# A change to a kernel

A Trainium2 kernel in raw Bass. Each change is traced through the code before it is run; then its result is given, and at the end why.

## The inputs

From the reference program:

~~~python
D_MODEL = 1024
BATCH = 1
SEQ = 1024
DEPTH = 1
DEC_BATCH = 8
DEC_SEQ = 4
PAST_LEN = 8192
PAGE_SIZE = 128
SSM_D_INNER = 1536
SSM_HEAD_DIM = 64
SSM_HEADS = SSM_D_INNER // SSM_HEAD_DIM
SSM_GROUPS = 4
SSM_HEADS_PER_GROUP = SSM_HEADS // SSM_GROUPS
SSM_STATE = 128
SSM_CONV = 4
SSM_CHUNK = 128
SSM_CONV_DIM = SSM_D_INNER + 2 * SSM_GROUPS * SSM_STATE
GM_WIDTH = 512
GM_GROUPS = 4
GM_GROUP_DIM = GM_WIDTH // GM_GROUPS
GM_CHUNK = 128
IN_DIM = SSM_D_INNER + SSM_CONV_DIM + SSM_HEADS + 2 * GM_WIDTH
MEM_LEN = 256
MEM_HEADS = 4
MEM_HEAD_DIM = D_MODEL // MEM_HEADS
MOE_GROUPS = 4
MOE_EXPERTS_PER_GROUP = 4
MOE_EXPERTS = MOE_GROUPS * MOE_EXPERTS_PER_GROUP
MOE_TOP_K = 2
MOE_D_FF = 512
MOE_BLOCK = 128
NORM_EPS = 1e-6
kernel_name = 'hybrid_ssd_gmlp_hmoe_decode_step'
~~~

The reference program's inputs, by name, type and shape:

~~~text
x_prompt: float32 [1, 1024, 1024]
x_sample: float32 [8, 4, 1024]
mem_prompt: float32 [1, 256, 1024]
state_ssm: float32 [1, 8, 24, 64, 128]
state_conv: float32 [1, 8, 3, 2560]
cache_mem_k: float32 [1, 8, 256, 4, 256]
cache_mem_v: float32 [1, 8, 256, 4, 256]
norm_mix: float32 [1, 1024]
w_in: float32 [1, 1024, 5144]
conv_w: float32 [1, 4, 2560]
conv_b: float32 [1, 2560]
dt_bias: float32 [1, 24]
a_log: float32 [1, 24]
d_skip: float32 [1, 24]
ssm_norm: float32 [1, 1536]
w_a_proj: float32 [1, 1536, 1024]
gm_ln_g: float32 [1, 512]
gm_ln_b: float32 [1, 512]
gm_ws: float32 [1, 4, 128, 128]
gm_bs: float32 [1, 4, 128]
w_b_proj: float32 [1, 512, 1024]
w_gate: float32 [1, 1024, 2048]
b_gate: float32 [1, 2048]
w_out: float32 [1, 1024, 1024]
norm_mem: float32 [1, 1024]
norm_memkv: float32 [1, 1024]
w_mem_q: float32 [1, 1024, 1024]
w_mem_k: float32 [1, 1024, 1024]
w_mem_v: float32 [1, 1024, 1024]
w_mem_o: float32 [1, 1024, 1024]
norm_ffn: float32 [1, 1024]
w_router_group: float32 [1, 1024, 4]
b_router_group: float32 [1, 4]
w_router_expert: float32 [1, 1024, 16]
b_router_expert: float32 [1, 4, 4]
w_expert_gate: float32 [1, 16, 1024, 512]
w_expert_up: float32 [1, 16, 1024, 512]
w_expert_down: float32 [1, 16, 512, 1024]
norm_final: float32 [1024]
~~~

## The kernel

This version passes the check below. Parts that the changes do not touch are left out, as marked.

~~~python
from contextlib import ExitStack
import numpy as np
import concourse.bass as bass
import concourse.mybir as mybir
from concourse.alu_op_type import AluOpType as ALU
ACT = mybir.ActivationFunctionType
AX = mybir.AxisListType.X
# ... lines 8 to 13 stand in the diff
SEQ = 1024
NB, LS = 8, 4
NS = NB * LS
T = SEQ + NS
NC = SEQ // P
NT = NC + 1
TP = NT * P
DK = D // P
H, HD, G, R, N = 24, 64, 4, 6, 128
DI = H * HD
GW = R * HD
CONV = 4
CD = DI + 2 * G * N
CF = CD // P
XF = DI // P
GM = 512
GMF = GM // P
ML, MH, MD = 256, 4, 256
MT = ML // P
NG, EPG = 4, 4
NE = NG * EPG
FF = 512
FK = FF // P
EPS = 1e-6
COL_XBC, COL_DT = DI, DI + CD
COL_U = COL_DT + H
# ... lines 40 to 46 stand in the diff
class Chain:
    def __init__(self, eng, sem, base=0):
        self.eng, self.sem, self.base, self.n = eng, sem, base, 0
    def done(self, ins):
        self.n += 1
        ins.then_inc(self.sem, 1)
        self.eng.wait_ge(self.sem, self.base + self.n)
def mid(ap, n):
    return ap.unsqueeze(1).to_broadcast([ap.shape[0], n, ap.shape[1]])
def last(ap, n):
    return ap.unsqueeze(2).to_broadcast([ap.shape[0], ap.shape[1], n])
# ... lines 58 to 60 left out
        self.ctx = ExitStack()
        self.names, self.sems, self.n_out = [], [], 0
    def sb(self, name, shape, dt=F32, ctx=None):
        if name in self.names:
            name = f"{name}_{len(self.names)}"
        self.names.append(name)
        return (ctx or self.ctx).enter_context(self.nc.sbuf_tensor(name, list(shape), dt))
# ... lines 68 to 70 left out
    def sem(self, name):
        s = self.nc.alloc_semaphore(name)
        self.sems.append(s)
        return s
# ... lines 75 to 81 left out
def stage_constants(g):
    nc, d = g.nc, g.d
    ps = g.psum
    with ExitStack() as ctx:
# ... lines 86 to 114 left out
        def _(pool):
# ... lines 116 to 122 left out
            one, sq = g.ones, [[1, P]]
# ... lines 124 to 137 left out
        def _(pe):
# ... lines 139 to 142 left out
            for f in range(CF):
                tr = nc.tensor.transpose(ps[:, 2, f * 3 * NB:(f + 1) * 3 * NB], sc[:, f * P:(f + 1) * P],
# ... lines 145 to 159 left out
def stage_norm(g, tag, x, gain, dst, tiles, x_dram=None, rows_dram=None):
    nc, ps = g.nc, g.psum
    RING = 3
# ... lines 163 to 170 left out
        s_x = g.sem(tag + "_x_loaded")
# ... lines 172 to 248 left out
    half = per_group // 2
    for s in range(2):
        for dst, src in src_of(0, s):
# ... lines 252 to 259 left out
    nc, ps, hT = g.nc, g.psum, g.R2T
# ... lines 261 to 272 left out
        s_w = [g.sem(f"r_w_loaded{i}") for i in range(2)]
# ... lines 274 to 281 left out
        s_v = g.sem("r_v_chain")
# ... lines 283 to 413 left out
CB_W = CB_S + NB * CB_B
CB_OUT = CB_W - (CONV - 1)
def stage_turned(g):
    nc, ps, hT = g.nc, g.psum, g.R2T
# ... lines 418 to 421 left out
        cb = g.sb("t_conv_in", [P, 2, CB_W], ctx=ctx)
# ... lines 423 to 426 left out
        s_w = [g.sem(f"t_w_loaded{i}") for i in range(2)]
# ... lines 428 to 432 left out
        s_c = g.sem("t_conv_chain")
# ... lines 434 to 442 left out
        first = 2 * T // P
# ... lines 444 to 550 left out
def stage_gmlp(g):
    nc, ps, d = g.nc, g.psum, g.d
    with ExitStack() as ctx:
# ... lines 554 to 556 left out
        sg = g.sb("g_s", [P, 2, G, P], ctx=ctx)
        s_w = g.sem("g_w_loaded")
# ... lines 559 to 564 left out
        s_u = g.sem("g_gated")
        block = ctx.enter_context(nc.Block("gmlp"))
        @block.sync
        def _(sp):
            sp.dma_start(wr[:], d["gm_ws"][0].rearrange("g t s -> t g s")).then_inc(s_w, 16)
            sp.wait_ge(s_z, 1)
            with nc.allow_non_contiguous_dma(reason="4 x 4 corners"):
                for b in range(NB):
                    for gg in range(G):
                        src = d["gm_ws"][0, gg, 0:LS, 0:LS].rearrange("t s -> s t")
# ... lines 575 to 579 left out
        def _(pe):
            pe.wait_ge(s_w, 16)
            for gg in range(G):
                tr = nc.tensor.transpose(ps[:, 0, gg * P:(gg + 1) * P], wr[:, gg, :], g.ident[:])
# ... lines 584 to 598 left out
        def _(dve):
# ... lines 600 to 603 left out
            nc.vector.tensor_tensor(ws[:], ws[:], mid(g.btri[:], G), ALU.mult).then_inc(s_wT, 1)
            for c in range(NT):
# ... lines 606 to 608 left out
                src = ps[:, b, 0:G * n].rearrange("p (g t) -> p g t", t=n)
                if c < NC:
                    nc.vector.tensor_tensor(s, src, g.bs[:], ALU.add).then_inc(s_sb, 1)
                else:
                    for gg in range(G):
                        op = nc.vector.tensor_tensor(s[:, gg, :].rearrange("p (b j) -> p b j", j=LS),
                                                     src[:, gg, :].rearrange("p (b j) -> p b j", j=LS),
                                                     mid(g.bs[:, gg, 0:LS], NB), ALU.add)
# ... lines 617 to 619 left out
                nc.vector.tensor_tensor(u, u, s, ALU.mult).then_inc(s_u, 1)
def stage_ssd(g):
    nc, ps = g.nc, g.psum
    XW = R * HD
    TX, YO, RB, YD, ST, YT = 0, 1, 3, 5, 6, 7
# ... lines 625 to 633 stand in the diff
        xdd = g.sb("s_xdd", [P, 2, XW], ctx=ctx)
        xsk = g.sb("s_xskip", [P, 2, XW], ctx=ctx)
        cbm = g.sb("s_cb", [P, 2, P], ctx=ctx)
        att = g.sb("s_att", [P, 2, R, P], ctx=ctx)
# ... lines 638 to 641 left out
        h = g.sb("s_h", [P, G, XW], ctx=ctx)
# ... lines 643 to 650 left out
        s_xdt, s_cbm, s_att, s_y1, s_y2, s_h = (g.sem("s_" + x) for x in (
# ... lines 652 to 655 left out
        s_ht, s_ho = g.sem("s_h_turned"), g.sem("s_h_rows_ready")
# ... lines 657 to 663 left out
        def _(sp):
            def load(c, gg):
                x = g.x_scr[c].rearrange("p f t -> p f t")
                sp.dma_start(xin[:, gg, 0:3, :], x[:, 3 * gg:3 * gg + 3, :]).then_inc(s_in[gg], 16)
                sp.dma_start(xin[:, gg, 3:5, :], x[:, XF + gg:CF:G, :]).then_inc(s_in[gg], 16)
# ... lines 669 to 683 left out
        def _(pe):
            pe.wait_ge(s_dtc, 1)
            def front(c, gg):
                n, q = c * 4 + gg, gg % 2
                xb = xin[:, gg]
                pe.wait_ge(s_in[gg], c * 32 + 32)
                pe.wait_ge(s_xr, n)
                for j in range(4):
                    tr = nc.tensor.transpose(ps[:, TX, j * P:(j + 1) * P], xb[:, j, :], g.ident[:])
# ... lines 693 to 704 left out
            def turn(c, gg):
                n, q = c * 4 + gg, gg % 2
                pe.wait_ge(s_yn, n + 3)
                pe.wait_ge(s_ye, n)
                for j in range(3):
                    tr = nc.tensor.transpose(ps[:, YT, j * P:(j + 1) * P], yn[:, q, j * P:(j + 1) * P], g.ident[:])
                tr.then_inc(s_yt, 1)
# ... lines 712 to 739 left out
            for j in range(XF):
                tr = nc.tensor.transpose(ps[:, j // 4, (j % 4) * P:(j % 4 + 1) * P],
# ... lines 742 to 836 left out
        def _(pool):
# ... lines 838 to 853 left out
            def back(c, gg):
# ... lines 855 to 858 left out
                nc.gpsimd.tensor_tensor(yz[:, q, :], y[:, q, :], xsk[:, q, :], ALU.add).then_inc(s_y3, 1)
                pool.wait_ge(s_y3, n + 1)
                pool.wait_ge(s_zin[gg], c * 16 + 16)
                nc.gpsimd.tensor_tensor(yz[:, q, :], yz[:, q, :], zin[:, gg, :], ALU.mult).then_inc(s_yz, 1)
                pool.wait_ge(s_ss, n + 1)
                nc.gpsimd.tensor_tensor(ss[:, q:q + 1], ss[:, q:q + 1], g.eps[:, 0:1], ALU.add).then_inc(s_ms, 1)
# ... lines 865 to 883 left out
def stage_ssd_sample(g):
    nc, ps, c = g.nc, g.psum, NC
    XW = R * HD
    gain = VEC["ssm_norm"]
    h_in = g.d["state_ssm"][0].rearrange("b h p n -> b (h p) n")
    with ExitStack() as ctx:
        xr = g.sb("q_rows", [NS, CD - G * N], ctx=ctx)
        xdt = g.sb("q_xdt", [NS, DI], ctx=ctx)
# ... lines 892 to 901 stand in the diff
        et = g.sb("q_etot", [P, XF, NB], ctx=ctx)
        y = g.sb("q_y", [NS, DI], ctx=ctx)
        yd = g.sb("q_ydiag", [NS, DI], ctx=ctx)
        ss = g.sb("q_ss", [NS, G], ctx=ctx)
# ... lines 906 to 908 left out
        s_p = g.sem("q_products")
        s_a = g.sem("q_act")
        s_v = g.sem("q_vector")
        s_g = g.sem("q_pool")
        s_ht = g.sem("q_h_turned")
        s_hc = g.sem("q_hT_ready")
# ... lines 915 to 925 left out
        def _(sp):
            for s in range(2):
                sp.dma_start(h0[:, s], h_in[s].rearrange("(j p) n -> p j n", p=P)).then_inc(s_h0[s], 16)
            sp.wait_ge(s_v, 5)
            sp.wait_ge(s_g, 1)
            sp.dma_start(zin, g.z_scr[c][0:NS, :]).then_inc(s_z, 16)
            def store(n, s):
                sp.wait_ge(s_hn, n + 1)
                sp.dma_start(g.out["ssm_s"][n].rearrange("(j p) n -> p j n", p=P), h0[:, s]).then_inc(s_ho[s], 16)
# ... lines 935 to 945 left out
        def _(pe):
# ... lines 947 to 951 left out
            for h in range(H):
                at = h * NS
# ... lines 954 to 963 left out
            for h in range(H):
                at = h * HD
# ... lines 966 to 969 left out
            with pe.Fori(0, NB // 2) as i:
                for s in range(2):
# ... lines 972 to 974 left out
                    for j in range(XF):
                        tr = nc.tensor.transpose(ps[:, j // 4, (j % 4) * P:(j % 4 + 1) * P], h0[:, s, j, :], g.ident[:])
# ... lines 977 to 990 left out
            for f in range(XF):
                tr = nc.tensor.transpose(ps[:, 0, f * NS:(f + 1) * NS], y[:, f * P:(f + 1) * P], g.ident[0:NS, 0:NS])
# ... lines 993 to 1089 left out
def stage_merge(g):
    nc, ps, d, hT, mT = g.nc, g.psum, g.d, g.R2T, g.R1T
    GA, GB, WA, WB = 0, DK, 2 * DK, 2 * DK + XF
    KT = WB + GMF
    wg = d["w_gate"][0].rearrange("(k p) n -> p k n", p=P)
# ... lines 1095 to 1098 left out
        sg = g.sb("m_gate", [P, 2, T], ctx=ctx)
        tb = g.sb("m_b", [P, T], ctx=ctx)
        s_w = [g.sem(f"m_w_loaded{i}") for i in range(2)]
# ... lines 1102 to 1169 left out
    nc, ps = g.nc, g.psum
# ... lines 1171 to 1173 left out
        s_w = [g.sem(f"{tag}_w_loaded{i}") for i in range(2)]
        s_x = g.sem(tag + "_x_loaded")
# ... lines 1176 to 1214 left out
    nc, ps, d = g.nc, g.psum, g.d
# ... lines 1216 to 1220 left out
        s_w = [g.sem(f"k_w_loaded{i}") for i in range(2)]
# ... lines 1222 to 1267 left out
    nc, ps = g.nc, g.psum
# ... lines 1269 to 1271 left out
        s_w = [g.sem(f"u_w_loaded{i}") for i in range(2)]
# ... lines 1273 to 1289 left out
def stage_attention(g, qT, kT, vr, oT):
    nc, ps = g.nc, g.psum
    S, PT, O = 0, 2, 4
# ... lines 1293 to 1297 left out
        nb = g.sb("b_nbias", [P, 2], ctx=ctx)
        sm = g.sb("b_sum", [P, 2], ctx=ctx)
        ri = g.sb("b_rsum", [P, 2], ctx=ctx)
        s_q, s_s, s_mx, s_nb, s_e, s_ri, s_pn, s_pt, s_pc, s_o, s_oc = (g.sem("b_" + x) for x in (
            "q_kept", "scores", "max", "nbias", "exp", "rsum", "p_normed", "p_turned", "pT_ready",
            "values", "o_written"))
# ... lines 1304 to 1326 left out
            def turn(c, h):
                n, q = c * 4 + h, h % 2
                pe.wait_ge(s_pn, n + 1)
                pe.wait_ge(s_pc, n + 1)
                for t in range(MT):
                    tr = nc.tensor.transpose(ps[:, PT + q, t * P:(t + 1) * P], pr[:, q, t * P:(t + 1) * P], g.ident[:])
                tr.then_inc(s_pt, 1)
# ... lines 1334 to 1414 left out
def stage_attention_sample(g, qT, oT):
    nc, ps, d = g.nc, g.psum, g.d
    k_in = d["cache_mem_k"][0].rearrange("b m h e -> b m (h e)")
    v_in = d["cache_mem_v"][0].rearrange("b m h e -> b m (h e)")
    KT, S, PT, O = 0, 4, 5, 6
    with ExitStack() as ctx:
# ... lines 1421 to 1427 left out
        s_v = [g.sem(f"d_v_loaded{i}") for i in range(2)]
        s_tr, s_ka, s_kv, s_s, s_mx, s_nb, s_e, s_ri, s_pn, s_pt, s_pc, s_o, s_oc = (g.sem("d_" + x) for x in (
# ... lines 1430 to 1433 left out
        def _(sp):
            def load(ring, src, s, sem):
                sp.dma_start(ring[:, s], src.rearrange("(t p) n -> p t n", p=P)).then_inc(sem, 16)
# ... lines 1437 to 1446 left out
        def _(pe):
            with pe.Fori(0, NB // 2) as i:
                for s in range(2):
# ... lines 1450 to 1453 left out
                    for k in range(DK):
                        for t in range(MT):
                            at = (k % 2) * ML + t * P
                            tr = nc.tensor.transpose(ps[:, KT + k // 2, at:at + P], kr[:, s, t, k * P:(k + 1) * P],
# ... lines 1458 to 1469 left out
                    for t in range(MT):
                        tr = nc.tensor.transpose(ps[:, PT, t * P:(t + 1) * P], pr[:, t * P:(t + 1) * P], g.ident[:])
# ... lines 1472 to 1493 left out
        def _(dve):
            with dve.Fori(0, NB) as n:
# ... lines 1496 to 1508 left out
                dve.wait_ge(s_o, n)
                nc.vector.tensor_copy(pT[:].rearrange("p t l -> p (t l)"), ps[:, PT, 0:ML]).then_inc(s_pc, 1)
                dve.wait_ge(s_o, n + 1)
                nc.vector.tensor_copy(oT[:, :, bass.ds(n * LS + SEQ, LS)],
                                      ps[:, O, 0:DK * NS].rearrange("p (k t) -> p k t", t=NS)[:, :, bass.ds(n * LS, LS)]
                                      ).then_inc(s_oc, 1)
def stage_router(g, hT, m):
    nc, ps, d = g.nc, g.psum, g.d
    NR = NG + NE
    with ExitStack() as ctx:
# ... lines 1519 to 1527 left out
        M = g.sb("o_picks", [P, 3, NT, NE], ctx=ctx)
        run = g.sb("o_before", [P, NT + 1, NE], ctx=ctx)
        pos = g.sb("o_pos", [P, NT, NE], ctx=ctx)
        cnt = g.sb("o_counts", [P, NE], ctx=ctx)
        nbk = g.sb("o_blocks", [P, NE], ctx=ctx)
        ends = g.sb("o_ends", [P, NE], ctx=ctx)
        base = g.sb("o_base", [P, NE], ctx=ctx)
        thr = g.sb("o_thresholds", [P, NT], ctx=ctx)
# ... lines 1536 to 1551 stand in the diff
        def _(sp):
            with nc.allow_non_contiguous_dma(reason="20 columns of the routers"):
                sp.dma_start(wr[:, :, 0:NG], d["w_router_group"][0].rearrange("(k p) n -> p k n", p=P)).then_inc(s_w, 16)
# ... lines 1555 to 1562 stand in the diff
            nc.gpsimd.iota(tok[:], [[P, NT]], 0, 1)
# ... lines 1564 to 1571 stand in the diff
            nc.gpsimd.memset(run[:, 0, :], 0.0).then_inc(s_c, 1)
            pool.wait_ge(s_c, 2)
            nc.gpsimd.memset(valid[0:NS, NC:NT], 1.0)
            nc.gpsimd.affine_select(low[:], low[:], [[1, NE], [-1, NE]], ALU.is_ge, 0.0, 0, 0).then_inc(s_c2, 1)
            pool.wait_ge(s_done, 1)
            pool.wait_ge(s_tz, 16)
            for c in range(NT):
                n = P if c < NC else NS
                for k in range(2):
                    nc.gpsimd.indirect_dma_start(
                        out=g.tok_scr, out_offset=bass.IndirectOffsetOnAxis(ap=m.slot[0:n, k, c:c + 1], axis=0),
                        in_=tok[0:n, c:c + 1], in_offset=None).then_inc(s_sc, 16)
            pool.wait_ge(s_sc, 16 * 2 * NT)
        @block.tensor
        def _(pe):
            pe.wait_ge(s_w, 64)
# ... lines 1588 to 1591 left out
            mm.then_inc(s_lg, 1)
            pe.wait_ge(s_p, 1)
# ... lines 1594 to 1596 left out
            nc.tensor.matmul(ps[:, 2, 0:NE], g.ones[:], run[:, NT, :], start=True, stop=True).then_inc(s_lg, 1)
        @block.scalar
        def _(act):
            act.wait_ge(s_x, 1)
            nc.scalar.activation(t4[:], t4[:], ACT.Exp).then_inc(s_x, 1)
            act.wait_ge(s_x, 3)
            nc.scalar.activation(sc[:, 0, :], sc[:, 0, :], ACT.Exp).then_inc(s_x, 1)
        @block.vector
        def _(dve):
            ch = Chain(dve, s_v)
            tt, ts = nc.vector.tensor_tensor, nc.vector.tensor_scalar
# ... lines 1608 to 1621 left out
            tt(t4[:], gl, tile4(mx[:, 0, :]), ALU.subtract).then_inc(s_v, 1)
            dve.wait_ge(s_v, ch.n)
            nc.vector.tensor_copy(sc[:, 1, :], mx[:, 0, :]).then_inc(s_x, 1)
# ... lines 1625 to 1630 left out
            dve.wait_ge(s_x, 2)
# ... lines 1632 to 1637 left out
            tt(sc[:, 0, :], mx[:, 2, :], mx[:, 1, :], ALU.subtract).then_inc(s_x, 1)
            dve.wait_ge(s_x, 4)
# ... lines 1640 to 1644 left out
            for k in range(2):
                ch.done(tt(M[:, k].rearrange("p c (g e) -> p c g e", e=EPG),
                           oh[:, 0].unsqueeze(3).to_broadcast([P, NT, NG, EPG]),
                           oh[:, 1 + k].unsqueeze(2).to_broadcast([P, NT, NG, EPG]), ALU.mult))
            ch.done(tt(M[:, 2], M[:, 0], M[:, 1], ALU.add))
            for c in range(NT):
                ch.done(tt(run[:, c + 1, :], run[:, c, :], M[:, 2, c, :], ALU.add))
            nc.vector.tensor_copy(pos[:, 0, 0:1], run[:, NT, 0:1]).then_inc(s_p, 1)
            dve.wait_ge(s_lg, 2)
# ... lines 1654 to 1659 stand in the diff
            ch.done(ts(base[:], base[:], float(P), None, ALU.mult))
            ch.done(tt(pos[:], ps[:, 1, 0:NT * NE].rearrange("p (c e) -> p c e", e=NE), mid(base[:], NT), ALU.add))
            for k in range(2):
# ... lines 1663 to 1821 stand in the diff
    with ExitStack() as ctx:
        a = g.sb("f_first", [P, RING, D], ctx=ctx)
        b = g.sb("f_second", [P, RING, D], ctx=ctx)
        y = g.sb("f_y", [P, RING, D], ctx=ctx)
        junk = g.sb("f_junk", [P, D], ctx=ctx)
        gf = g.sb("f_gain", [P, D], ctx=ctx)
        ss = g.sb("f_ss", [P, NT], ctx=ctx)
        s_g = g.sem("f_gain_loaded")
        s_l = [g.sem(f"f_gathered{i}") for i in range(RING)]
        s_a, s_x, s_ss, s_ms, s_rs, s_y = (g.sem("f_" + x_) for x_ in (
            "first_added", "x_ready", "squares", "mean", "rstd", "y_ready"))
        s_o = [g.sem(f"f_stored{i}") for i in range(RING)]
# ... lines 1834 to 1837 left out
        def _(sp):
            sp.dma_start(gf[:], g.flat["norm_final"].partition_broadcast(P)).then_inc(s_g, 16)
            for c in range(NT):
                sp.wait_ge(s_y, c + 1)
                dst = g.out["y_p"][c * P:(c + 1) * P, :] if c < NC else g.out["y_s"]
                sp.dma_start(dst, y[0:rows(c), c % RING, :]).then_inc(s_o[c % RING], 16)
            for q in range(RING):
                sp.wait_ge(s_o[q], 16 * (NT // RING))
        @block.gpsimd
        def _(pool):
            def gather(c):
                n, q = rows(c), c % RING
                for k, dst in enumerate((a, b)):
                    nc.gpsimd.indirect_dma_start(
                        out=dst[0:n, q, :], out_offset=None, in_=g.moe_scr,
                        in_offset=bass.IndirectOffsetOnAxis(ap=m.slot[0:n, k, c:c + 1], axis=0)).then_inc(s_l[q], 16)
# ... lines 1854 to 1864 left out
        def _(act):
            for c in range(NT):
                n = rows(c)
                act.wait_ge(s_x, c + 1)
# ... lines 1869 to 1871 left out
        def _(dve):
            def add(c):
# ... lines 1874 to 1876 left out
                nc.vector.scalar_tensor_tensor(xc, a[0:n, q, :], m.wt[0:n, 0, c:c + 1], xc, ALU.mult, ALU.add).then_inc(s_a, 1)
                dve.wait_ge(s_a, c + 1)
                nc.vector.scalar_tensor_tensor(xc, b[0:n, q, :], m.wt[0:n, 1, c:c + 1], xc, ALU.mult, ALU.add).then_inc(s_x, 1)
            dve.wait_ge(s_g, 16)
            add(0)
            for c in range(NT):
                n, q = rows(c), c % RING
                if c + 1 < NT:
                    add(c + 1)
                dve.wait_ge(s_rs, c + 1)
                if c >= RING:
                    dve.wait_ge(s_o[q], 16 * (c // RING))
                nc.vector.scalar_tensor_tensor(y[0:n, q, :], x[0:n, c, :], ss[0:n, c:c + 1], gf[0:n, :],
                                               ALU.mult, ALU.mult).then_inc(s_y, 1)
class Tables:
# ... lines 1892 to 1899 stand in the diff
    for n in ("conv_w", "conv_b", "norm_mix", "norm_mem", "norm_memkv", "norm_ffn", "b_gate", "ssm_norm",
              "dt_bias", "d_skip", "gm_ln_g", "gm_ln_b", "gm_bs", "b_router_group", "b_router_expert", "norm_final"):
        a = d[n]
        names = " ".join("abcd"[:len(a.shape)])
        flat[n] = a.rearrange(f"{names} -> ({names})") if len(a.shape) > 1 else a
    g.flat = flat
    g.x_scr = nc.dram_tensor("x_scr", [NC, P, CF, P], F32, kind="Internal").ap()
# ... lines 1907 to 1912 stand in the diff
        g.ident = g.sb("ident", [P, P])
        g.ones = g.sb("ones", [P, P])
        g.tri = g.sb("tri", [P, P])
        g.stri = g.sb("stri", [P, P])
        g.same = g.sb("same", [NS, NS])
        g.btri = g.sb("btri", [NS, NS])
        g.colmask = g.sb("colmask", [P, NB, NS])
        g.rowmask = g.sb("rowmask", [NS, NB])
        g.mhalf = g.sb("mhalf", [P, 16])
        g.eps = g.sb("eps", [P, 1])
# ... lines 1923 to 1937 stand in the diff
            g.aneg = g.sb("aneg", [P, H], ctx=mix)
            g.dt = g.sb("dt", [P, NT, H], ctx=mix)
            g.dta = g.sb("dta", [P, NT, H], ctx=mix)
            g.acs = g.sb("acs", [P, NT, H], ctx=mix)
# ... lines 1942 to 1975 left out
        with ExitStack() as at:
# ... lines 1977 to 1988 left out
            stage_attention_sample(g, qT, g.R1T)
        stage_add_rows(g, "w_mem_o", g.R1T, d["w_mem_o"][0], g.R2)
# ... lines 1991 to 1993 left out
        with ExitStack() as mo:
            m = Tables(g, mo)
            with ExitStack() as gr:
# ... lines 1997 to 2002 stand in the diff
            stage_experts(g, m)
            stage_final(g, g.R2, m)
def stage_row_gain(g, row):
    nc = g.nc
    s = g.sem("ffn_gain_loaded")
    with nc.Block("row_gain") as block:
        @block.sync
        def _(sp):
            sp.dma_start(row[:], g.flat["norm_ffn"].partition_broadcast(P)).then_inc(s, 16)
# ... lines 2012 to 2037 left out
~~~

## The check

Each version is built for the chip and then run in the instruction-level simulator with its race detector on. The run must end, and the outputs must be finite and agree with the reference within bounds. A version can fail by a data race, a semaphore race, a deadlock, NaN or inf, wrong values, a read of memory that it has not written, or a refusal by the build. The simulator fills memory that was never written with NaN and refuses most reads of bytes that still belong to an earlier tile.

## Change 1, to the kernel above

~~~diff
--- before.py
+++ after.py
@@ -8,6 +8,7 @@
 F32 = mybir.dt.float32
 I32 = mybir.dt.int32
 U32 = mybir.dt.uint32
+F32R = mybir.dt.float32r
 P = 128
 BANK = 512
 D = 1024
@@ -40,7 +41,6 @@
 COL_V = COL_U + GM
 SLAB = T // 3
 NBLK = (2 * T + P - 1) // P + NE
-NBLK += NBLK % 2
 NSLOT = NBLK * P
 SCALE = MD ** -0.5
 BIG = 1.0e30
@@ -625,9 +625,9 @@
     gain = VEC["ssm_norm"]
     STEPS = NC * G
     with ExitStack() as ctx:
-        xin = g.big1[:, 0:G * 5 * P].rearrange("p (g f t) -> p g f t", g=G, t=P)
-        zin = g.big1[:, CD:CD + DI].rearrange("p (g w) -> p g w", g=G)
-        ho = g.big1[:, CD + DI:CD + 2 * DI].rearrange("p (f n) -> p f n", n=N)
+        xin = g.big[:, 0:G * 5 * P].rearrange("p (g f t) -> p g f t", g=G, t=P)
+        zin = g.big[:, CD:CD + DI].rearrange("p (g w) -> p g w", g=G)
+        ho = g.big[:, CD + DI:CD + 2 * DI].rearrange("p (f n) -> p f n", n=N)
         dtc = g.sb("s_dta", [P, 2, H], ctx=ctx)
         xrb = g.sb("s_xrow", [P, 2, XW + P], ctx=ctx)
         xdt = g.sb("s_xdt", [P, 2, XW], ctx=ctx)
@@ -892,10 +892,10 @@
         xdd = g.sb("q_xdd", [NS, DI], ctx=ctx)
         xsk = g.sb("q_xskip", [NS, DI], ctx=ctx)
         zin = xr[:, 0:DI]
-        bm = g.big1[0:NS, 0:NB * G * N].rearrange("p (b n) -> p b n", b=NB)
+        bm = g.big[0:NS, 0:NB * G * N].rearrange("p (b n) -> p b n", b=NB)
         H0 = NB * G * N
-        h0 = g.big1[:, H0:H0 + 2 * DI].rearrange("p (s f n) -> p s f n", s=2, n=N)
-        hT = g.big1[:, H0 + 2 * DI:H0 + 3 * DI]
+        h0 = g.big[:, H0:H0 + 2 * DI].rearrange("p (s f n) -> p s f n", s=2, n=N)
+        hT = g.big[:, H0 + 2 * DI:H0 + 3 * DI]
         cm = g.sb("q_c_masked", [P, 2, G, NS], ctx=ctx)
         cbm = g.sb("q_cb", [NS, G, NS], ctx=ctx)
         att = g.sb("q_att", [NS, H, NS], ctx=ctx)
@@ -1536,16 +1536,12 @@
         prio = g.sb("o_priority", [P, 4], ctx=ctx)
         low = g.sb("o_lower", [P, NE, NE], ctx=ctx)
         c9 = g.sb("o_c9", [P, NE, NT], ctx=ctx)
-        bid = g.sb("o_block_ids", [P, NBLK], ctx=ctx)
-        cb = g.sb("o_cb", [P, NBLK, NE], ctx=ctx)
-        be = g.sb("o_block_expert", [P, NBLK], ctx=ctx)
-        half = g.sb("o_even", [P, NBLK // 2], ctx=ctx)
         valid = g.sb("o_valid", [P, NT], ctx=ctx)
         dst = g.sb("o_dest", [P, 2, NT], ctx=ctx)
         tok = g.sb("o_tokens", [P, NT], U32, ctx=ctx)
         zt = g.sb("o_zero", [P, NSLOT // P + 1], U32, ctx=ctx)
-        s_w, s_c, s_c2, s_lg, s_v, s_x, s_p, s_tz, s_sc, s_done = (g.sem("o_" + x) for x in (
-            "w_loaded", "constants", "constants2", "logits", "vector", "exp", "prefix", "table_zeroed",
+        s_res, s_w, s_c, s_c2, s_lg, s_v, s_x, s_p, s_tz, s_sc, s_done = (g.sem("o_" + x) for x in (
+            "residual_stored", "w_loaded", "constants", "constants2", "logits", "vector", "exp", "prefix", "table_zeroed",
             "scattered", "tables"))
         block = ctx.enter_context(nc.Block("router"))
         @block.sync
@@ -1555,8 +1551,16 @@
                 sp.dma_start(wr[:, :, NG:NR], d["w_router_expert"][0].rearrange("(k p) n -> p k n", p=P)).then_inc(s_w, 16)
             sp.dma_start(rb[:, 0:NG], g.flat["b_router_group"].partition_broadcast(P)).then_inc(s_w, 16)
             sp.dma_start(rb[:, NG:NR], g.flat["b_router_expert"].partition_broadcast(P)).then_inc(s_w, 16)
+            for ap, dst in g.residual(g.R2):
+                sp.dma_start(dst, ap).then_inc(s_res, 16)
             sp.wait_ge(s_c, 1)
             sp.dma_start(g.tok_scr.rearrange("(p b) o -> p (b o)", p=P), zt[:]).then_inc(s_tz, 16)
+            sp.wait_ge(s_lg, 1)
+            for p in range(GU):
+                g.load_piece(sp, 0, p)
+            sp.wait_ge(s_res, 32)
+            for p in range(GU, PIECES):
+                g.load_piece(sp, 0, p)
         @block.gpsimd
         def _(pool):
             nc.gpsimd.memset(zt[:], 0).then_inc(s_c, 1)
@@ -1564,8 +1568,6 @@
             it = dict(allow_small_or_imprecise_dtypes=True)
             nc.gpsimd.iota(thr[:], [[P, NT]], 0, 0, **it)
             nc.gpsimd.iota(prio[:], [[-1, 4]], 4, 0, **it)
-            nc.gpsimd.iota(bid[:], [[1, NBLK]], 0, 0, **it)
-            nc.gpsimd.iota(half[:], [[2, NBLK // 2]], 0, 0, **it)
             nc.gpsimd.memset(low[:], 1.0)
             nc.gpsimd.memset(valid[:, 0:NC], 1.0)
             nc.gpsimd.memset(valid[:, NC:NT], 0.0)
@@ -1654,6 +1656,7 @@
             ch.done(nc.vector.tensor_copy(cnt[:], ps[:, 2, 0:NE]))
             ch.done(tt(c9[:], last(cnt[:], NT), mid(thr[:], NE), ALU.is_gt))
             ch.done(nc.vector.tensor_reduce(nbk[:], c9[:], AX, ALU.add))
+            ch.done(ts(nbk[:], nbk[:], 1.0, None, ALU.max))
             ch.done(tt(low[:], low[:], mid(nbk[:], NE), ALU.mult))
             ch.done(nc.vector.tensor_reduce(ends[:], low[:], AX, ALU.add))
             ch.done(tt(base[:], ends[:], nbk[:], ALU.subtract))
@@ -1663,159 +1666,284 @@
                 ch.done(tt(t16[:], pos[:], M[:, k], ALU.mult))
                 ch.done(nc.vector.tensor_reduce(dst[:, k, :], t16[:], AX, ALU.add))
             ch.done(nc.vector.tensor_copy(m.slot[:], dst[:]))
-            ch.done(tt(cb[:], mid(ends[:], NBLK), last(bid[:], NE), ALU.is_le))
-            ch.done(nc.vector.tensor_reduce(be[:], cb[:], AX, ALU.add))
-            ch.done(ts(be[:], be[:], float(NE - 1), None, ALU.min))
-            ch.done(nc.vector.tensor_copy(m.bexp[:], be[:]))
-            ch.done(ts(half[:], half[:], ends[:, NE - 1:NE], None, ALU.is_lt))
-            ch.done(nc.vector.tensor_reduce(be[:, 0:1], half[:], AX, ALU.add))
-            nc.vector.tensor_copy(m.pairs[:], be[:, 0:1]).then_inc(s_done, 1)
+            ch.done(ts(base[:], base[:], 1.0 / P, None, ALU.mult))
+            ch.done(nc.vector.tensor_copy(m.start[:], base[:]))
+            ch.done(ts(nbk[:], nbk[:], -1.0, None, ALU.add))
+            nc.vector.tensor_copy(m.more[:], nbk[:]).then_inc(s_done, 1)
+PC = DK * FF // 2
+PIECES = 6
+GU = 4
+DW = PIECES - GU
+def place_pieces(g):
+    d = g.d
+    weights = [d[n][0].rearrange("e (k p) n -> e p k n", p=P)
+               for n in ("w_expert_gate", "w_expert_up", "w_expert_down")]
+    g.pieces = g.big[:, 0:PIECES * PC].rearrange("p (q n) -> p q n", n=PC)
+    g.s_piece = [g.sem(f"e_piece_loaded{i}") for i in range(PIECES)]
+    def load_piece(sp, e, p):
+        half, kt = p % 2, (DK, DK, FK)[p // 2] // 2
+        src = weights[p // 2][e][:, half * kt:(half + 1) * kt, :]
+        sp.dma_start(g.pieces[:, p, :].rearrange("p (k n) -> p k n", k=kt), src).then_inc(g.s_piece[p], 16)
+    g.load_piece = load_piece
 def stage_experts(g, m):
     nc, ps, d = g.nc, g.psum, g.d
     X, GA, UP, HT, DN = 0, 2, 3, 4, 5
-    weg = d["w_expert_gate"][0].rearrange("e (k p) n -> e p k n", p=P)
-    weu = d["w_expert_up"][0].rearrange("e (k p) n -> e p k n", p=P)
-    wed = d["w_expert_down"][0].rearrange("e (k p) n -> e p k n", p=P)
     out_v = g.moe_scr.rearrange("(b p) n -> b p n", p=P)
     with ExitStack() as ctx:
-        wg = g.sb("e_wg", [P, 2, DK, FF], ctx=ctx)
-        wu = g.sb("e_wu", [P, 2, DK, FF], ctx=ctx)
-        wd = g.sb("e_wd", [P, 2, FK, D], ctx=ctx)
+        raw, s_w = g.pieces, g.s_piece
+        wh = g.sb("e_w_high", [P, PIECES, PC], F32R, ctx=ctx)
+        wl = g.sb("e_w_low", [P, PIECES, PC], F32R, ctx=ctx)
         tab = g.sb("e_table", [P, NBLK + 1], U32, ctx=ctx)
-        idx = g.sb("e_idx", [P, 2, 1], U32, ctx=ctx)
-        xb = g.sb("e_x", [P, 2, D], ctx=ctx)
-        xT = g.sb("e_xT", [P, 2, DK, P], ctx=ctx)
+        idx = g.sb("e_idx", [P, 1], U32, ctx=ctx)
+        xb = g.sb("e_x", [P, D], ctx=ctx)
+        xh = g.sb("e_xT_high", [P, DK, P], F32R, ctx=ctx)
+        xl = g.sb("e_xT_low", [P, DK, P], F32R, ctx=ctx)
         sg = g.sb("e_silu", [P, FF], ctx=ctx)
         hh = g.sb("e_h", [P, FF], ctx=ctx)
-        hT = g.sb("e_hT", [P, FK, P], ctx=ctx)
-        ob = g.sb("e_out", [P, 2, D], ctx=ctx)
+        hth = g.sb("e_hT_high", [P, FK, P], F32R, ctx=ctx)
+        htl = g.sb("e_hT_low", [P, FK, P], F32R, ctx=ctx)
+        ob = g.sb("e_out", [P, D], ctx=ctx)
         s_t = g.sem("e_table_loaded")
-        s_wgu = [g.sem(f"e_gate_up_loaded{i}") for i in range(2)]
-        s_wd = [g.sem(f"e_down_loaded{i}") for i in range(2)]
         s_ix = g.sem("e_idx_ready")
         s_go = g.sem("e_waited")
-        s_x = [g.sem(f"e_x_gathered{i}") for i in range(2)]
-        s_xt, s_xc, s_g, s_u, s_sg, s_h, s_ht, s_hc, s_dn, s_oa, s_ov = (g.sem("e_" + x) for x in (
-            "x_turned", "xT_ready", "gate", "up", "silu", "h", "h_turned", "hT_ready", "down",
-            "out_lower", "out_upper"))
-        s_o = [g.sem(f"e_stored{i}") for i in range(2)]
+        s_x = g.sem("e_x_gathered")
+        s_wh, s_wl, s_dh, s_dl, s_res, s_xt, s_xh, s_xl, s_g, s_u, s_sg, s_h, s_ht, s_hh, s_hl, s_dn, s_oc, s_o, s_of = (
+            g.sem("e_" + x) for x in (
+                "w_high", "w_low", "down_high", "down_low", "residual_loaded", "x_turned", "x_high", "x_low", "gate", "up", "silu",
+                "h", "h_turned", "h_high", "h_low", "down", "out_copied", "out_stored", "out_free"))
         block = ctx.enter_context(nc.Block("experts"))
-        def pairs(eng):
-            return eng.value_load(m.pairs[0:1, 0:1], min_val=1, max_val=NBLK // 2)
+        def start(eng, e):
+            return eng.value_load(m.start[0:1, bass.ds(e, 1)], min_val=0, max_val=NBLK)
+        def more(eng, e):
+            return eng.value_load(m.more[0:1, bass.ds(e, 1)], min_val=0, max_val=NBLK)
+        def within(b):
+            return nc.s_assert_within(b, 0, NBLK - 2, skip_runtime_bounds_check_because=(
+                "an expert's blocks are at most its slots over 128 and one more, NBLK - 1 in all"))
+        def each_block(eng, plain, last_of):
+            def expert(e, final):
+                first, n = start(eng, e), more(eng, e)
+                with eng.If(n > 0):
+                    with eng.Fori(0, n) as i:
+                        plain(e, i, within(first + i))
+                last_of(e, n, within(first + n), final)
+            with eng.Fori(0, NE - 1) as e:
+                expert(e, False)
+            expert(NE - 1, True)
+        def flat(ap):
+            return ap.rearrange("p b t -> p (b t)")
         @block.sync
         def _(sp):
             with nc.allow_non_contiguous_dma(reason="one slot's token per element"):
                 sp.dma_start(tab[:], g.tok_scr.rearrange("(b p) o -> p (b o)", p=P)).then_inc(s_t, 16)
-            np_ = pairs(sp)
-            with sp.Fori(0, np_) as i:
-                for s in range(2):
-                    e = sp.value_load(m.bexp[0:1, bass.ds(i * 2 + s, 1)], min_val=0, max_val=NE - 1)
-                    sp.wait_ge(s_u, i * 2 + s + 1)
-                    sp.dma_start(wg[:, s], weg[e]).then_inc(s_wgu[s], 16)
-                    sp.dma_start(wu[:, s], weu[e]).then_inc(s_wgu[s], 16)
-                    sp.wait_ge(s_dn, i * 2 + s + 1)
-                    sp.dma_start(wd[:, s], wed[e]).then_inc(s_wd[s], 16)
+            def load(e, pieces):
+                for p in pieces:
+                    if p < GU:
+                        sp.wait_ge(s_wl, (e - 1) * GU + p + 1)
+                    else:
+                        sp.wait_ge(s_dl, (e - 1) * DW + p - GU + 1)
+                    g.load_piece(sp, e, p)
+            load(1, range(GU))
+            with sp.Fori(0, NE - 2) as e:
+                load(e + 2, range(GU))
+                load(e + 1, range(GU, PIECES))
+            load(NE - 1, range(GU, PIECES))
+            sp.wait_ge(s_wl, NE * GU)
+            sp.wait_ge(s_dl, NE * DW)
+            for ap, src in g.residual(g.R2):
+                sp.dma_start(ap, src).then_inc(s_res, 16)
+            sp.wait_ge(s_res, 32)
         @block.gpsimd
         def _(pool):
             pool.wait_ge(s_t, 16)
-            def gather(b, s, k):
+            def gather(b):
                 pool.wait_ge(s_xt, b + 1)
-                nc.gpsimd.tensor_copy(idx[:, s, :], tab[:, bass.ds(b, 1)]).then_inc(s_ix, 1)
+                pool.sem_inc(s_go, 1)
+                nc.gpsimd.tensor_copy(idx[:], tab[:, bass.ds(b, 1)]).then_inc(s_ix, 1)
                 pool.wait_ge(s_ix, b + 1)
                 pool.sem_inc(s_go, 1)
                 nc.gpsimd.indirect_dma_start(
-                    out=xb[:, s, :], out_offset=None, in_=g.h_scr,
-                    in_offset=bass.IndirectOffsetOnAxis(ap=idx[:, s, 0:1], axis=0)).then_inc(s_x[s], 16)
-            np_ = pairs(pool)
-            gather(0, 0, 0)
-            with pool.Fori(0, np_) as i:
-                gather(i * 2 + 1, 1, i)
-                gather(i * 2 + 2, 0, i)
+                    out=xb[:], out_offset=None, in_=g.h_scr,
+                    in_offset=bass.IndirectOffsetOnAxis(ap=idx[:, 0:1], axis=0)).then_inc(s_x, 16)
+            def finish(b):
+                pool.wait_ge(s_oc, b + 1)
+                pool.sem_inc(s_go, 1)
+                nc.gpsimd.dma_start(out_v[b], ob[:]).then_inc(s_o, 16)
+                pool.wait_ge(s_o, b * 16 + 16)
+                pool.sem_inc(s_of, 1)
+            for b in range(3):
+                gather(b)
+            nb = within(start(pool, NE - 1) + more(pool, NE - 1))
+            with pool.Fori(0, nb) as b:
+                gather(b + 3)
+                finish(b)
+            finish(nb)
+            pool.wait_ge(s_x, nb * 16 + 48)
+            pool.sem_inc(s_go, 1)
         @block.tensor
         def _(pe):
-            pe.sem_inc(s_u, 2)
-            pe.sem_inc(s_dn, 2)
-            pe.sem_inc(s_xt, 2)
-            def turn(b, s, landed):
-                pe.wait_ge(s_x[s], landed)
-                pe.wait_ge(s_xc, b)
+            pe.sem_inc(s_xt, 1)
+            def turn(b):
+                pe.wait_ge(s_x, b * 16 + 16)
+                pe.wait_ge(s_xl, b)
                 for k in range(DK):
                     tr = nc.tensor.transpose(ps[:, X + k // 4, (k % 4) * P:(k % 4 + 1) * P],
-                                             xb[:, s, k * P:(k + 1) * P], g.ident[:])
+                                             xb[:, k * P:(k + 1) * P], g.ident[:])
                 tr.then_inc(s_xt, 1)
-            np_ = pairs(pe)
-            turn(0, 0, 16)
-            with pe.Fori(0, np_) as i:
-                for s in range(2):
-                    b = i * 2 + s
-                    pe.wait_ge(s_xc, b + 1)
-                    pe.wait_ge(s_wgu[s], i * 32 + 32)
-                    pe.wait_ge(s_sg, b)
-                    for k in range(DK):
-                        mm = nc.tensor.matmul(ps[:, GA, :], xT[:, s, k, :], wg[:, s, k, :],
-                                              start=(k == 0), stop=(k == DK - 1))
-                    mm.then_inc(s_g, 1)
-                    pe.wait_ge(s_h, b)
-                    for k in range(DK):
-                        mm = nc.tensor.matmul(ps[:, UP, :], xT[:, s, k, :], wu[:, s, k, :],
-                                              start=(k == 0), stop=(k == DK - 1))
-                    mm.then_inc(s_u, 1)
-                    turn(b + 1, 1 - s, i * 16 + 16 + 16 * s)
-                    pe.wait_ge(s_h, b + 1)
-                    pe.wait_ge(s_hc, b)
-                    for k in range(FK):
-                        tr = nc.tensor.transpose(ps[:, HT, k * P:(k + 1) * P], hh[:, k * P:(k + 1) * P], g.ident[:])
-                    tr.then_inc(s_ht, 1)
-                    pe.wait_ge(s_hc, b + 1)
-                    pe.wait_ge(s_wd[s], i * 16 + 16)
-                    pe.wait_ge(s_oa, b)
-                    pe.wait_ge(s_ov, b)
-                    for j in range(2):
-                        for k in range(FK):
-                            mm = nc.tensor.matmul(ps[:, DN + j, :], hT[:, k, :], wd[:, s, k, j * BANK:(j + 1) * BANK],
-                                                  start=(k == 0), stop=(k == FK - 1))
-                    mm.then_inc(s_dn, 1)
+            def product(bank, ah, al, p, kt, n, col, split):
+                for k in range(kt):
+                    half = k // (kt // 2)
+                    if k % (kt // 2) == 0:
+                        split(half)
+                    q, at = p + half, (k % (kt // 2)) * n + col
+                    w_h, w_l = wh[:, q, at:at + BANK], wl[:, q, at:at + BANK]
+                    nc.tensor.matmul(ps[:, bank, :], ah[:, k, :], w_h, start=(k == 0), stop=False)
+                    nc.tensor.matmul(ps[:, bank, :], ah[:, k, :], w_l, start=False, stop=False)
+                    mm = nc.tensor.matmul(ps[:, bank, :], al[:, k, :], w_h, start=False, stop=(k == kt - 1))
+                return mm
+            def hidden(e, b):
+                pe.wait_ge(s_xl, b + 1)
+                pe.wait_ge(s_sg, b)
+                product(GA, xh, xl, 0, DK, FF, 0, lambda i: pe.wait_ge(s_wl, e * GU + 1 + i)).then_inc(s_g, 1)
+                pe.wait_ge(s_h, b)
+                product(UP, xh, xl, 2, DK, FF, 0, lambda i: pe.wait_ge(s_wl, e * GU + 3 + i)).then_inc(s_u, 1)
+                turn(b + 1)
+            def down(e, b):
+                pe.wait_ge(s_hl, b + 1)
+                pe.wait_ge(s_oc, b)
+                for j in range(2):
+                    mm = product(DN + j, hth, htl, 4, FK, D, j * BANK,
+                                 lambda i: pe.wait_ge(s_dl, e * DW + 1 + i))
+                mm.then_inc(s_dn, 1)
+            def turn_h(b):
+                pe.wait_ge(s_h, b + 1)
+                pe.wait_ge(s_hl, b)
+                for k in range(FK):
+                    tr = nc.tensor.transpose(ps[:, HT, k * P:(k + 1) * P], hh[:, k * P:(k + 1) * P], g.ident[:])
+                tr.then_inc(s_ht, 1)
+            def others(e, first):
+                n = more(pe, e)
+                with pe.If(n > 0):
+                    with pe.Fori(0, n) as i:
+                        b = within(first + i)
+                        hidden(e, b + 1)
+                        down(e, b)
+                        turn_h(b + 1)
+            turn(0)
+            hidden(0, 0)
+            turn_h(0)
+            others(0, 0)
+            with pe.Fori(0, NE - 1) as e:
+                b = within(start(pe, e) + more(pe, e))
+                hidden(e + 1, b + 1)
+                down(e, b)
+                turn_h(b + 1)
+                others(e + 1, b + 1)
+            down(NE - 1, within(start(pe, NE - 1) + more(pe, NE - 1)))
         @block.scalar
         def _(act):
-            def keep(b, s):
-                act.wait_ge(s_xt, b + 3)
-                act.wait_ge(s_u, b + 1)
-                nc.scalar.copy(xT[:, s].rearrange("p k t -> p (k t)"),
-                               ps[:, X:X + 2, :].rearrange("p b t -> p (b t)")).then_inc(s_xc, 1)
-            np_ = pairs(act)
-            keep(0, 0)
-            with act.Fori(0, np_) as i:
-                for s in range(2):
-                    b = i * 2 + s
-                    act.wait_ge(s_g, b + 1)
-                    act.wait_ge(s_h, b)
-                    nc.scalar.activation(sg[:], ps[:, GA, :], ACT.Silu).then_inc(s_sg, 1)
-                    keep(b + 1, 1 - s)
-                    act.wait_ge(s_dn, b + 3)
-                    act.wait_ge(s_o[s], i * 16)
-                    nc.scalar.copy(ob[:, s, 0:BANK], ps[:, DN, :]).then_inc(s_oa, 1)
-                    act.wait_ge(s_oa, b + 1)
-                    act.wait_ge(s_ov, b + 1)
-                    act.dma_start(out_v[b], ob[:, s, :]).then_inc(s_o[s], 16)
-            for s in range(2):
-                act.wait_ge(s_o[s], np_ * 16)
-                act.sem_inc(s_go, 1)
+            def copy_(dst, src):
+                return nc.scalar.activation(dst, src, ACT.Copy)
+            def turned(b):
+                act.wait_ge(s_xt, b + 2)
+                act.wait_ge(s_u, b)
+                copy_(xh[:].rearrange("p k t -> p (k t)"), flat(ps[:, X:X + 2, :])).then_inc(s_xh, 1)
+            def high(e, p):
+                act.wait_ge(s_w[p], e * 16 + 16)
+                copy_(wh[:, p, :], raw[:, p, :]).then_inc(s_wh, 1)
+            def high_down(e, p):
+                act.wait_ge(s_w[p], e * 16 + 16)
+                copy_(wh[:, p, :], raw[:, p, :]).then_inc(s_dh, 1)
+            def silu(b):
+                act.wait_ge(s_g, b + 1)
+                act.wait_ge(s_h, b)
+                nc.scalar.activation(sg[:], ps[:, GA, :], ACT.Silu).then_inc(s_sg, 1)
+            def h_high(b):
+                act.wait_ge(s_ht, b + 1)
+                act.wait_ge(s_dn, b)
+                copy_(hth[:].rearrange("p k t -> p (k t)"), ps[:, HT, :]).then_inc(s_hh, 1)
+            def down_parts(e):
+                act.wait_ge(s_dn, start(act, e))
+                high_down(e, 4)
+                high_down(e, 5)
+            def out(n):
+                act.wait_ge(s_dn, n)
+                act.wait_ge(s_of, n)
+                copy_(ob[:], flat(ps[:, DN:DN + 2, :])).then_inc(s_oc, 1)
+            def plain(e, i, b):
+                silu(b)
+                turned(b + 1)
+                with act.If(b > 0):
+                    out(b)
+                with act.If(i < 1):
+                    down_parts(e)
+                h_high(b)
+            def last_of(e, n, b, final):
+                silu(b)
+                if not final:
+                    high(e + 1, 0)
+                    high(e + 1, 1)
+                turned(b + 1)
+                if not final:
+                    high(e + 1, 2)
+                    high(e + 1, 3)
+                with act.If(b > 0):
+                    out(b)
+                with act.If(n < 1):
+                    down_parts(e)
+                h_high(b)
+                if final:
+                    out(b + 1)
+            act.sem_inc(s_of, 1)
+            turned(0)
+            for p in range(GU):
+                high(0, p)
+            each_block(act, plain, last_of)
         @block.vector
         def _(dve):
-            np_ = pairs(dve)
-            with dve.Fori(0, np_) as i:
-                for s in range(2):
-                    b = i * 2 + s
-                    dve.wait_ge(s_sg, b + 1)
-                    dve.wait_ge(s_u, b + 3)
-                    dve.wait_ge(s_ht, b)
-                    nc.vector.tensor_tensor(hh[:], sg[:], ps[:, UP, :], ALU.mult).then_inc(s_h, 1)
-                    dve.wait_ge(s_ht, b + 1)
-                    dve.wait_ge(s_dn, b + 2)
-                    nc.vector.tensor_copy(hT[:].rearrange("p k t -> p (k t)"), ps[:, HT, :]).then_inc(s_hc, 1)
-                    dve.wait_ge(s_dn, b + 3)
-                    dve.wait_ge(s_o[s], i * 16)
-                    nc.vector.tensor_copy(ob[:, s, BANK:D], ps[:, DN + 1, :]).then_inc(s_ov, 1)
+            def turned(b):
+                dve.wait_ge(s_xh, b + 1)
+                nc.vector.tensor_tensor(xl[:].rearrange("p k t -> p (k t)"), flat(ps[:, X:X + 2, :]),
+                                        xh[:].bitcast(F32).rearrange("p k t -> p (k t)"), ALU.subtract).then_inc(s_xl, 1)
+            def low(e, p):
+                dve.wait_ge(s_wh, e * GU + p + 1)
+                nc.vector.tensor_tensor(wl[:, p, :], raw[:, p, :], wh[:, p, :].bitcast(F32),
+                                        ALU.subtract).then_inc(s_wl, 1)
+            def gated(b):
+                dve.wait_ge(s_sg, b + 1)
+                dve.wait_ge(s_u, b + 1)
+                dve.wait_ge(s_ht, b)
+                nc.vector.tensor_tensor(hh[:], sg[:], ps[:, UP, :], ALU.mult).then_inc(s_h, 1)
+            def h_low(b):
+                dve.wait_ge(s_hh, b + 1)
+                nc.vector.tensor_tensor(htl[:].rearrange("p k t -> p (k t)"), ps[:, HT, :],
+                                        hth[:].bitcast(F32).rearrange("p k t -> p (k t)"), ALU.subtract).then_inc(s_hl, 1)
+            def down_parts(e):
+                for p in range(GU, PIECES):
+                    dve.wait_ge(s_dh, e * DW + p - GU + 1)
+                    nc.vector.tensor_tensor(wl[:, p, :], raw[:, p, :], wh[:, p, :].bitcast(F32),
+                                            ALU.subtract).then_inc(s_dl, 1)
+            def plain(e, i, b):
+                gated(b)
+                turned(b + 1)
+                with dve.If(i < 1):
+                    down_parts(e)
+                h_low(b)
+            def last_of(e, n, b, final):
+                if not final:
+                    low(e + 1, 0)
+                    low(e + 1, 1)
+                gated(b)
+                turned(b + 1)
+                if not final:
+                    low(e + 1, 2)
+                    low(e + 1, 3)
+                with dve.If(n < 1):
+                    down_parts(e)
+                h_low(b)
+            turned(0)
+            for p in range(GU):
+                low(0, p)
+            each_block(dve, plain, last_of)
 def stage_final(g, x, m):
     nc = g.nc
     RING = 3
@@ -1892,8 +2020,8 @@
     def __init__(self, g, ctx):
         self.wt = g.sb("wt", [P, 2, NT], ctx=ctx)
         self.slot = g.sb("slot", [P, 2, NT], U32, ctx=ctx)
-        self.bexp = g.sb("bexp", [P, NBLK], I32, ctx=ctx)
-        self.pairs = g.sb("pairs", [P, 1], I32, ctx=ctx)
+        self.start = g.sb("start", [P, NE], I32, ctx=ctx)
+        self.more = g.sb("more", [P, NE], I32, ctx=ctx)
 def build(nc, d, out, stages=99):
     g = Prog(nc, d, out, stages)
     flat = {}
@@ -1907,6 +2035,7 @@
     g.z_scr = nc.dram_tensor("z_scr", [NT, P, DI], F32, kind="Internal").ap()
     g.h_scr = nc.dram_tensor("h_scr", [TP, D], F32, kind="Internal").ap()
     g.moe_scr = nc.dram_tensor("moe_scr", [NSLOT, D], F32, kind="Internal").ap()
+    res_scr = nc.dram_tensor("res_scr", [TP, D], F32, kind="Internal").ap()
     g.tok_scr = nc.dram_tensor("tok_scr", [NSLOT + P, 1], U32, kind="Internal").ap()
     with g.ctx as top:
         g.psum = top.enter_context(nc.psum_tensor("psum", [P, 8, BANK], F32))
@@ -1923,15 +2052,19 @@
         g.veca = g.sb("veca", [P, VEC_A])
         g.vecb = g.sb("vecb", [P, VEC_B])
         g.s_out = nc.alloc_semaphore("outputs_stored")
-        big1 = g.big1 = g.sb("big1", [P, NT * D])
-        big2 = g.sb("big2", [P, NT * D])
-        g.R1, g.R2 = (b[:].rearrange("p (t n) -> p t n", n=D) for b in (big1, big2))
-        g.R1T, g.R2T = (b[:].rearrange("p (k t) -> p k t", t=TP) for b in (big1, big2))
+        g.big = g.sb("big", [P, 2 * NT * D])
+        big1, big2 = g.big[:, 0:NT * D], g.big[:, NT * D:]
+        g.R1, g.R2 = (b.rearrange("p (t n) -> p t n", n=D) for b in (big1, big2))
+        g.R1T, g.R2T = (b.rearrange("p (k t) -> p k t", t=TP) for b in (big1, big2))
         def gain(name):
             return g.vecb[:, VEC[name]:VEC[name] + DK]
         def x_load(x):
             return [(x[:, 0:NC, :], d["x_prompt"][0].rearrange("(t p) n -> p t n", p=P)),
                     (x[0:NS, NC, :], d["x_sample"].rearrange("b t n -> (b t) n"))]
+        def residual(x):
+            return [(x[:, 0:NC, :], res_scr[0:SEQ, :].rearrange("(t p) n -> p t n", p=P)),
+                    (x[0:NS, NC, :], res_scr[SEQ:T, :])]
+        g.residual = residual
         with ExitStack() as mix:
             g.dtb = g.sb("dtb", [P, H], ctx=mix)
             g.dskip = g.sb("dskip", [P, H], ctx=mix)
@@ -1997,6 +2130,7 @@
                 row = g.sb("ffn_gain_row", [P, D], ctx=gr)
                 stage_row_gain(g, row)
                 stage_norm(g, "norm_ffn", g.R2, gain("norm_ffn"), g.R1T, NT, rows_dram=(g.h_scr, row))
+            place_pieces(g)
             stage_router(g, g.R1T, m)
             if stages < 7:
                 return
~~~

### Trace

1. Hunks in order.
- Adds `F32R`; drops the rounding of `NBLK`, so NBLK = (2112+127)//128 + 16 = 33 and NSLOT = 4224.
- SSD and sample-SSD views move from `g.big1` to `g.big`.
- Router: removes `bid`, `cb`, `be`, `half`; adds `s_res`, a residual store and piece loads on SP; clamps `nbk` to at least 1; writes `m.start` and `m.more`.
- `place_pieces`: 6 pieces of 2048 floats in `g.big`, six semaphores.
- Experts: high/low F32R operands; banks X 0-1, GA 2, UP 3, HT 4, DN 5-6; 19 named semaphores; per-expert loops.
- `Tables` gets two [P,16] I32 tables; `build` gets `res_scr`, one `g.big` and `g.residual`.

2. Views. `g.big` has 18432 columns. SSD ends at CD+2*DI = 2560+3072 = 5632; the sample stage ends at 4096+4608 = 8704. Both stay below 9216, the old `big1`, and the R1/R2 halves keep their sizes. Growth is nil.

3. Space in experts. Weights were 96 KiB; `wh` and `wl` are 48 KiB each, again 96. The small tiles fall from 30 to 24 KiB. The footprint shrinks.

4. Is 33 blocks enough when an empty expert counts as one? With at least one non-empty expert the sum is at most (2112 + 127 + 15*128)/128 = 32.49, so 32 blocks, last index 31 = NBLK-2. That agrees with `within`. `thr` has nine thresholds and one expert gets at most 1056 slots, so nine blocks suffice. `tab` has 34 columns; the last gather in the loop is `nb-1+3` ≤ 33, in range. `tok_scr` has 4352 = 34*128 entries, all zeroed by `zt` with 34 columns, so padding gathers row 0. `out_v` has 33 blocks, stores reach 31.

5. Router arithmetic. `base = ends - nbk` is scaled by 128 and used by `pos`; only later is it scaled by 1/128 (exact) and copied to `m.start`. `nbk` is lowered by 1 only after `low`, `ends` and `base` used it. Each is chained; the last raises `s_done`. The removed iotas had only removed readers.

6. Piece loads against live data. Pieces 0-3 fill columns 0..8191 (R1T, the router's `hT`); `sp.wait_ge(s_lg, 1)` orders them after the logits matmuls, and PE completes matmuls in program order. Piece 4 covers 8192..10239 and piece 5 up to 12287, reaching R2. `sp.wait_ge(s_res, 32)` needs both stores (16 each), the full count. In experts, the reload into R2 waits `s_wl` ≥ 64 and `s_dl` ≥ 32; each low follows its high, so both readers of raw are finished. It then waits 32 on the new `s_res` before `stage_final` reads R2. The untouched rows 32..127 of tile NC are not needed by `rows(c)`-limited reads.

7. Do the piece semaphores survive from router to experts? They are made by `g.sem` before `stage_router`. What uses `g.sems` (lines 75 to 81) is left out; no printed line clears them.

8. SP ring. `load(1, 0..3)` waits `s_wl` ≥ p+1, from `low(0,p)` in the prologue. Trip e=0: `load(2,p)` waits 4+p+1, `low(1,p)` in `last_of(0)`; then `load(1,4)` waits `s_dl` ≥ 1, `down_parts(0)`, whose data came in the router. Could `load(2,..)` block what `last_of(0)` needs? That block needs only expert 1's pieces 0-3, already issued. Trip 13: `load(15, 0..3)` and `load(14, 4..5)`; afterwards `load(15, 4..5)`. Sixteen loads per piece match `e*16+16`, and each next load follows the wait on the former, so no two DMAs share a count in flight.

9. PE order for block b: hidden(b), down(b-1), turn_h(b). Prologue: `s_xt`=1, turn(0) gives 2, hidden(0) includes turn(1). Expert e with n more: `others` runs hidden(e,b+1), down(e,b); the outer trip crosses with hidden(e+1,b+1). `start(e+1)` = start+more+1 = b+1, consistent.

10. ACT and DVE for block b. ACT silu(b) needs `s_g`=b+1. At an expert's end, `high(e+1,0/1)` overwrites `wh` 0,1, read by the gate product just finished; 2,3 follow `turned(b+1)`, which waits `s_u` ≥ b+1. `wl` follows through `s_wh`. Down pieces wait `s_dn` ≥ start(e), so every previous down is finished. Counts: `s_wh` 4 per expert, `s_dh` 2 per expert, equal to the waits. Single-block expert: n<1 in `last_of`; otherwise i<1 in `plain`; exactly one runs.

11. Cycle search. hidden(b+1) needs `s_xl` ≥ b+2, DVE `turned(b+1)`, needing ACT `turned(b+1)`, needing turn(b+1) in hidden(b). down(b) needs `s_hl` ≥ b+1 and `s_oc` ≥ b: `out(b)` waits down(b-1) and precedes `h_high(b)`. h_high(b) needs turn_h(b), which needs gated(b). DVE's `low(e+1,0)` before gated(b) needs ACT's high after silu(b), not gated(b). No cycle appears.

12. Output and gather. `out(n)` waits `s_of` ≥ n: one initial increment plus finish(n-2). Pool reaches finish(0) after gather(3), which needs turn(2) in hidden(1); ACT's out(2) comes at block 2, later. Last: finish(nb) waits `s_oc` ≥ nb+1, given by final `out(b+1)`. gather(nb+2) waits `s_xt` ≥ nb+3, given by turn(nb+1). Total `s_x` is 16*(nb+3). gather(b+1) waits turn(b), which waited for gather b, so `idx`, `xb` and `s_x` are never shared in flight.

13. PSUM. X: ACT reads, DVE reads after `s_xh`, PE rewrites after `s_xl`. HT is the same with `s_hh`, `s_hl`. GA waits `s_sg`, UP waits `s_h`, DN waits `s_oc`. Only ACT reads DN. Each group starts at k=0 with `w_h`, ends at the last `al`, and has its bank to itself.

14. Indices and operands. Gate pieces are 4 k-tiles of 512, down pieces 2 of 1024; `at` = 1*1024+512, +512 ends at 2048. Each subtract has one PSUM input at most. Both matmul operands are F32R, each written as F32R by ACT or DVE, so a rounding rule for producers would be met. The Trainium skill does not say how many bits F32R keeps; high*high + high*low + low*high drops only low*low. Semaphore tuples count 11/11 and 19/19. Eight semaphores are added; the total cannot be formed.

15. Weighing. No race, cycle or range fault follows from the printed lines. The riskiest access is piece 4's load across R1T and R2, closed by `sp.wait_ge(s_lg, 1)` with `sp.wait_ge(s_res, 32)`. Residual doubt sits with the unseen handling of `g.sems` and builder acceptance of nested register loops. The forecast is a pass.

Verdict before the run: it passes the check (chance of passing: 75 in 100).

### Result

The version passed the check.

## Why change 1 passed

A near version was refused by the build:

~~~text
ValueError: I-6900 (InstTensorCopy): ins[0], tensor 'psum', is in PSUM, which the Pool engine (nc.gpsimd) cannot read or write, and the compiler refuses it. Issue this instruction on nc.vector or nc.scalar, or give it a tensor in SBUF
  line 2127, in build: stage_experts(g, m)
  line 1755, in stage_experts: @block.gpsimd
  line 1780, in _: finish(b)
  line 1771, in finish: nc.gpsimd.tensor_copy(ob[:], flat(ps[:, DN:DN + 2, :])).then_inc(s_oc, 1)
~~~

From that version to this one (the hunks that bear on the fault; one other is left out):

~~~diff
--- before.py
+++ after.py
@@ -1708,8 +1708,8 @@
         s_go = g.sem("e_waited")
         s_x = g.sem("e_x_gathered")
-        s_wh, s_wl, s_dh, s_dl, s_res, s_xt, s_xh, s_xl, s_g, s_u, s_sg, s_h, s_ht, s_hh, s_hl, s_dn, s_oc, s_o = (
+        s_wh, s_wl, s_dh, s_dl, s_res, s_xt, s_xh, s_xl, s_g, s_u, s_sg, s_h, s_ht, s_hh, s_hl, s_dn, s_oc, s_o, s_of = (
             g.sem("e_" + x) for x in (
                 "w_high", "w_low", "down_high", "down_low", "residual_loaded", "x_turned", "x_high", "x_low", "gate", "up", "silu",
-                "h", "h_turned", "h_high", "h_low", "down", "out_copied", "out_stored"))
+                "h", "h_turned", "h_high", "h_low", "down", "out_copied", "out_stored", "out_free"))
         block = ctx.enter_context(nc.Block("experts"))
         def start(eng, e):
@@ -1766,11 +1766,9 @@
                     in_offset=bass.IndirectOffsetOnAxis(ap=idx[:, 0:1], axis=0)).then_inc(s_x, 16)
             def finish(b):
-                pool.wait_ge(s_dn, b + 1)
-                pool.wait_ge(s_o, b * 16)
-                pool.sem_inc(s_go, 1)
-                nc.gpsimd.tensor_copy(ob[:], flat(ps[:, DN:DN + 2, :])).then_inc(s_oc, 1)
                 pool.wait_ge(s_oc, b + 1)
                 pool.sem_inc(s_go, 1)
                 nc.gpsimd.dma_start(out_v[b], ob[:]).then_inc(s_o, 16)
+                pool.wait_ge(s_o, b * 16 + 16)
+                pool.sem_inc(s_of, 1)
             for b in range(3):
                 gather(b)
@@ -1845,14 +1842,16 @@
         @block.scalar
         def _(act):
+            def copy_(dst, src):
+                return nc.scalar.activation(dst, src, ACT.Copy)
             def turned(b):
                 act.wait_ge(s_xt, b + 2)
                 act.wait_ge(s_u, b)
-                nc.scalar.copy(xh[:].rearrange("p k t -> p (k t)"), flat(ps[:, X:X + 2, :])).then_inc(s_xh, 1)
+                copy_(xh[:].rearrange("p k t -> p (k t)"), flat(ps[:, X:X + 2, :])).then_inc(s_xh, 1)
             def high(e, p):
                 act.wait_ge(s_w[p], e * 16 + 16)
-                nc.scalar.copy(wh[:, p, :], raw[:, p, :]).then_inc(s_wh, 1)
+                copy_(wh[:, p, :], raw[:, p, :]).then_inc(s_wh, 1)
             def high_down(e, p):
                 act.wait_ge(s_w[p], e * 16 + 16)
-                nc.scalar.copy(wh[:, p, :], raw[:, p, :]).then_inc(s_dh, 1)
+                copy_(wh[:, p, :], raw[:, p, :]).then_inc(s_dh, 1)
             def silu(b):
                 act.wait_ge(s_g, b + 1)
@@ -1862,12 +1861,18 @@
                 act.wait_ge(s_ht, b + 1)
                 act.wait_ge(s_dn, b)
-                nc.scalar.copy(hth[:].rearrange("p k t -> p (k t)"), ps[:, HT, :]).then_inc(s_hh, 1)
+                copy_(hth[:].rearrange("p k t -> p (k t)"), ps[:, HT, :]).then_inc(s_hh, 1)
             def down_parts(e):
                 act.wait_ge(s_dn, start(act, e))
                 high_down(e, 4)
                 high_down(e, 5)
+            def out(n):
+                act.wait_ge(s_dn, n)
+                act.wait_ge(s_of, n)
+                copy_(ob[:], flat(ps[:, DN:DN + 2, :])).then_inc(s_oc, 1)
             def plain(e, i, b):
                 silu(b)
                 turned(b + 1)
+                with act.If(b > 0):
+                    out(b)
                 with act.If(i < 1):
                     down_parts(e)
@@ -1882,7 +1887,12 @@
                     high(e + 1, 2)
                     high(e + 1, 3)
+                with act.If(b > 0):
+                    out(b)
                 with act.If(n < 1):
                     down_parts(e)
                 h_high(b)
+                if final:
+                    out(b + 1)
+            act.sem_inc(s_of, 1)
             turned(0)
             for p in range(GU):
~~~

The place that the near version broke is the way a down product leaves PSUM. Banks DN and DN+1 must be read by ScalarE or VectorE, while Pool issues the store. In this version ACT's `out(n)` runs `copy_(ob[:], flat(ps[:, DN:DN + 2, :])).then_inc(s_oc, 1)`, and Pool's `finish` only issues `nc.gpsimd.dma_start(out_v[b], ob[:])`, whose source is SBUF.

The near version had `nc.gpsimd.tensor_copy(ob[:], flat(ps[:, DN:DN + 2, :]))` inside `finish`. Its message names exactly that: I-6900, `ins[0]`, tensor 'psum', which Pool cannot read or write. The PSUM page states the same rule, so message and page agree.

Moving the copy to ACT puts the writer of `ob` and the issuer of its store on two engines, so the slot needs a handshake. `pool.wait_ge(s_oc, b + 1)` orders the store after the copy. `pool.wait_ge(s_o, b * 16 + 16)`, `pool.sem_inc(s_of, 1)` and ACT's `act.wait_ge(s_of, n)` order the next copy after the landed store. With one initial increment, `s_of` ≥ n means finish(n-2) is done. PE's `pe.wait_ge(s_oc, b)` guards the banks. The run passed with these; omitting one is not run.

The trace in hindsight. The forecast was right. Steps 12 and 13 decided it: step 13's "Only ACT reads DN" is the fact the near version broke, and step 12 counted the `s_of` handshake that this placement needs. Neither step stated that Pool has no access to PSUM, nor checked `finish` against that rule.

Recounted: at most 32 blocks, last gather 33 in 34 columns, `s_x` total 16*(nb+3), eight added semaphores net.

Step 7 rested on the left-out handling of `g.sems`, step 6 on the left-out `rows`. The pass settles, for this build and simulator, the doubts about piece semaphores kept across stages, nested register loops and the F32R operands. It does not settle how many bits F32R keeps on a chip.

To carry over. When a PSUM evacuation is moved between engines, check that the reader is ScalarE or VectorE and never Pool, then recount the semaphore that frees the staging tile if its writer and the issuer of its store are now different engines.
